# A change to a kernel

A Trainium2 kernel in raw Bass. Each change is traced through the code before it is run; then its result is given, and at the end why.

## The inputs

From the reference program:

~~~python
D_MODEL = 1024
BATCH = 1
SEQ = 256
DEPTH = 1
HEAD_DIM_A = 64
N_HEADS_A = 8
WIDTH_A = N_HEADS_A * HEAD_DIM_A
DILATED_BRANCHES = ((128, 1), (512, 4), (2048, 16))
N_HEADS_B = 8
QK_NOPE_DIM = 64
QK_ROPE_DIM = 32
V_HEAD_DIM = 64
QK_HEAD_DIM_B = QK_NOPE_DIM + QK_ROPE_DIM
Q_LORA_RANK = 768
KV_LORA_RANK = 256
WIDTH_B = N_HEADS_B * V_HEAD_DIM
ROPE_THETA = 10000.0
MIX_WIDTH = WIDTH_A + WIDTH_B
D_FF = 4 * D_MODEL
REL_BUCKETS = 32
REL_MAX_DIST = 2048
Q_BLOCK = 128
EPS = 1e-6
IN_SPLITS = (WIDTH_A, WIDTH_A, WIDTH_A, Q_LORA_RANK, KV_LORA_RANK, QK_ROPE_DIM)
IN_WIDTH = sum(IN_SPLITS)
DEPTH_2 = 2
PLE_DIM = 256
N_HEADS = 16
HEAD_DIM = 64
ATT_DIM = N_HEADS * HEAD_DIM
NSA_KV_HEADS = 4
NSA_KV_DIM = NSA_KV_HEADS * HEAD_DIM
CMP_BLOCK = 32
CMP_STRIDE = 16
CMP_HIDDEN = 256
SEL_BLOCK = 64
SEL_TOPN = 16
WINDOW = 512
NSA_Q_BLOCK = 64
NSA_PROJ = ATT_DIM + 6 * NSA_KV_DIM + 3 * N_HEADS
MOBA_KV_HEADS = 4
MOBA_KV_DIM = MOBA_KV_HEADS * HEAD_DIM
MOBA_BLOCK = 256
def setup_inputs(seed=0):
    out = dict(first_inputs(seed))
    for name, value in second_inputs(seed + 1).items():
        if name != "x":
            out[name + "_2"] = value
    return out
def setup_inputs(seed=0):
    import zlib
    import numpy as np
    out = dict(_drawn_inputs(seed))
    spreads = {}
    factors = {'qnorm_a_g': 4.199,
     'knorm_a_g': 4.011,
     'cq_norm_g': 5.852,
     'ckv_norm_g': 3.437,
     'qnorm_b_g': 3.586,
     'knorm_b_g': 3.232,
     'ln_ple_2': 5.016,
     'a_q_norm_2': 6.274,
     'a_k_norm_2': 4.851,
     'a_ck_pos_2': 7.173,
     'kv_norm_2': 3.31,
     'k_norm_shared_2': 5.31,
     'b_q_norm_2': 5.324,
     'moe_b_group_2': 6.15,
     'moe_b_expert_2': 3.996}
    for name, (base, spread) in spreads.items():
        noise = np.random.default_rng([zlib.crc32(name.encode()), seed]).standard_normal(out[name].shape)
        drawn = base * np.exp(spread * noise) if base else spread * noise
        out[name] = jnp.asarray(drawn.astype(out[name].dtype))
    for name, factor in factors.items():
        out[name] = (out[name] * factor).astype(out[name].dtype)
    return out
~~~

## The kernel

This version passes the check below. Parts that the changes do not touch are left out, as marked.

~~~python
import math
import numpy as np
TOKENS, TILES, P = 256, 2, 128
D_MODEL, KB = 1024, 8
HEADS_A, DIM_A = 8, 64
Q_RANK, KV_RANK, NOPE, ROPE = 768, 256, 64, 32
DIM_B = NOPE + ROPE
IN_WIDTH = 3 * HEADS_A * DIM_A + Q_RANK + KV_RANK + ROPE
NSA_WIDTH = 1024 + 6 * 256 + 48
HEADS, KV_HEADS, DIM = 16, 4, 64
N_CMP, CMP_PAD = 15, 16
EXPERTS, GROUPS, PER_GROUP = 32, 4, 8
# ... lines 13 to 16 left out
UNITS, RAW, UNIT = 32, 3, 3072
# ... lines 18 to 34 left out
def route_table():
    t = np.zeros((P, ROUTE_WIDTH), np.float32)
    def put(name, value, rows=P):
        at, width = ROUTE[name]
        t[:rows, at:at + width] = value
# ... lines 40 to 57 left out
def constant_table():
    t = np.zeros((P, TABLE_WIDTH), np.float32)
    def put(name, value, rows=P):
        at, width = TABLE[name]
        t[:rows, at:at + width] = value.reshape(rows, width)
# ... lines 63 to 90 left out
def build_program(nc, a, out):
# ... lines 92 to 110 left out
    rows = sb("rows", [P, TILES, D_MODEL])
# ... lines 112 to 120 left out
    stat = sb("stat", [P, 1400])
# ... lines 122 to 127 left out
    parts = nc.alloc_sbuf_tensor_at("parts", [P, 2, 2, UNIT], F32R, offset=region + RAW * UNIT * 4)
# ... lines 129 to 184 left out
    rope_tmp = rows[:, 1, 0:512].rearrange("p (x h d) -> p x h d", x=4, h=8)
# ... lines 186 to 222 left out
    x_split, x_high_made = sem("x_split"), sem("x_high_made")
    in_high, in_split, down_high, down_split = (sem(n) for n in ("in_high", "in_split", "down_high", "down_split"))
    cleared = sem("cleared")
    squares_summed, roots_taken, rooted = (sem(n) for n in ("squares_summed", "roots_taken", "rooted"))
# ... lines 227 to 229 left out
    dve_step, pool_step, mix_step = sem("dve_step"), sem("pool_step"), sem("mix_step")
# ... lines 231 to 250 left out
    logits_made, shifted, exped, cw_ready = (sem(n) for n in ("logits_made", "shifted", "exped", "cw_ready"))
# ... lines 252 to 295 left out
        layer = len(unit_at) - 1
# ... lines 297 to 312 left out
    def linear(w, k, n_cols, operand, dest, kind, norm=None, norm_part=0):
# ... lines 314 to 319 left out
        for width in wide:
            group = []
            for t in range(TILES):
                engine = "dve" if kind == "add" or (kind == "copy" and t == 1) else "act"
                took[engine] += 1
                group.append(dict(m=len(lins), width=width, t=t, operand=operand, dest=dest[:, t, c0:c0 + width],
                                  kind=kind, engine=engine, took=took[engine],
                                  scale=norm and norm["parts"][norm_part][3]["scale"][:, t:t + 1],
                                  rooted=norm and norm["rooted"] + norm_part + 1))
# ... lines 329 to 375 left out
    def root(n, dim, n_part=P):
# ... lines 377 to 379 left out
        roots.append(dict(m=len(roots), sum=v[0], root=v[1], mean=v[2], tmp=v[3], first=v[4], scale=v[5], dim=dim))
# ... lines 381 to 383 left out
    def scales(r, lo, n):
        return r["scale"].rearrange("p (t h) -> p t h", t=TILES)[:, :, lo:lo + n]
    norms = []
    def norm(sources):
        n = dict(m=len(norms), parts=[(s, d, w, root(TILES, w)) for s, d, w in sources],
                 sums=sum(len(x["parts"]) for x in norms) * TILES,
                 rooted=sum(len(x["parts"]) for x in norms))
        norms.append(n)
        return n
    n_mix = norm([(h, rows, D_MODEL)])
# ... lines 394 to 396 left out
    n_lat = norm([(proj[:, :, 1536:2304], rows[:, :, 0:Q_RANK], Q_RANK),
                  (proj[:, :, 2304:2560], rows[:, :, Q_RANK:Q_RANK + KV_RANK], KV_RANK)])
# ... lines 399 to 414 left out
    n_ffn = norm([(h, rows, D_MODEL)])
    t_ffn = turn(h, KB, [(x_high, gains["norm_ffn_g"], x_low)])
    units()
    n_nsa = norm([(h, rows, D_MODEL)])
# ... lines 419 to 433 left out
    n_moe, t_moe = [None, None], [None, None]
    n_ple, t_ple, t_embed, l_embed, l_gate = ([None, None] for _ in range(5))
    def moe_and_ple(layer):
        n_moe[layer] = norm([(h, rows, D_MODEL)])
# ... lines 438 to 441 left out
        n_ple[layer] = norm([(h, rows, D_MODEL)])
# ... lines 443 to 446 left out
    n_moba = norm([(h, rows, D_MODEL)])
# ... lines 448 to 467 left out
    def core(heads_here, at, gate=None, add=False):
# ... lines 469 to 511 left out
    def act_norm(act, n):
        for i, (src, dest, width, r) in enumerate(n["parts"]):
# ... lines 514 to 518 left out
    def act_root(act, r):
        nc.scalar.activation(r["root"], r["sum"], ACT.Sqrt, scale=1.0 / r["dim"],
# ... lines 521 to 526 left out
    def dve_root(dve, r, signal=None):
# ... lines 528 to 533 left out
        last = nc.vector.tensor_tensor(r["scale"], r["first"], r["tmp"], ALU.mult)
# ... lines 535 to 538 left out
    def dve_norm(dve, n):
        for i, (src, dest, _, r) in enumerate(n["parts"]):
            dve_root(dve, r, rooted)
# ... lines 542 to 553 left out
    def take_turn(eng, jobs, engine):
        for j in jobs:
# ... lines 556 to 562 left out
            if "heads" in j:
# ... lines 564 to 566 left out
                if engine == "act":
                    last = nc.scalar.copy(to, src) if gain is None else nc.scalar.activation(to, src, ACT.Copy,
                                                                                             scale=gain)
# ... lines 570 to 574 left out
            for d in j["dests"]:
                dest, gain = d[0], d[1]
                if gain is None:
# ... lines 578 to 581 left out
                    elif split:
                        last = nc.vector.tensor_tensor(d[2][:, j["j"]:j["j"] + 2, :], src, to, ALU.subtract)
# ... lines 584 to 586 left out
                for kk in range(2):
                    k = j["j"] + kk
                    src = bank[:, b, kk * 256:kk * 256 + 256]
                    if engine == "act":
                        last = nc.scalar.activation(dest[:, k, :], src, ACT.Copy, scale=gain[:, k:k + 1])
                    elif split:
                        last = nc.vector.scalar_tensor_tensor(out=d[2][:, k, :], in0=src, scalar=gain[:, k:k + 1],
                                                              in1=dest[:, k, :], op0=ALU.mult, op1=ALU.subtract)
# ... lines 595 to 619 left out
    def split(eng, number, engine):
# ... lines 621 to 631 left out
        else:
            eng.wait_ge(weights_high, number + 1)
            nc.vector.tensor_tensor(low, raw_weights, high, ALU.subtract).then_inc(weights_split, 1)
# ... lines 635 to 638 left out
    def take_linear(eng, jobs, engine):
        for group in zip(jobs[0::2], jobs[1::2]):
# ... lines 641 to 643 left out
            for j in group:
# ... lines 645 to 647 left out
                if j["rooted"]:
                    eng.wait_ge(rooted, j["rooted"])
# ... lines 650 to 652 left out
                elif j["kind"] == "gate":
                    nc.scalar.activation(j["dest"], src, ACT.Sigmoid, scale=j["scale"]).then_inc(act_took, 1)
                elif j["rooted"] and engine == "act":
                    nc.scalar.activation(j["dest"], src, ACT.Copy, scale=j["scale"]).then_inc(act_took, 1)
                elif j["rooted"]:
                    nc.vector.tensor_scalar(j["dest"], src, j["scale"], None, ALU.mult).then_inc(dve_took, 1)
# ... lines 659 to 667 left out
    def scale_heads(engine, view, scale, signal):
        n, d = view.shape[2], view.shape[3]
        for t in range(TILES):
            last = engine.tensor_tensor(view[:, t], view[:, t], scale[:, t].unsqueeze(2).to_broadcast([P, n, d]),
# ... lines 672 to 708 left out
    def dve_latent_sums(dve):
# ... lines 710 to 714 left out
        dve_link(dve, nc.vector.tensor_reduce(r_bk["sum"], rows[:, 0, :].rearrange("p (h d) -> p h d", d=64), AX.X,
# ... lines 716 to 832 left out
    def dve_shift_compressed(dve):
# ... lines 834 to 836 left out
        nc.vector.tensor_tensor(rows_, rows_, c_share[:, :].unsqueeze(2).to_broadcast([P, TILES * HEADS, CMP_PAD]),
                                ALU.subtract).then_inc(c_shifted, 1)
# ... lines 839 to 926 left out
    def pe_in(pe, u, i=0):
# ... lines 928 to 931 left out
        for k in range(KB):
            for n, (w, x) in enumerate(((HIGH, x_high), (HIGH, x_low), (LOW, x_high))):
                mm = nc.tensor.matmul(bank[:, b, 0:256], parts[:, u % 2, w, k * P:(k + 1) * P], x[:, k, :],
                                      start=k == 0 and n == 0, stop=k == KB - 1 and n == 2)
        mm.then_inc(hid_made, 1)
    def pe_down(pe, u, i=0):
        pe.wait_ge(down_split, OPEN + u + 1 + i * BODY)
        pe.wait_ge(hid_ready, u + 1 + i * BODY)
        for t in range(TILES):
            for x, w in ((HIGH, HIGH), (HIGH, LOW), (LOW, HIGH)):
                for half in range(2):
                    mm = nc.tensor.matmul(bank[:, 2 * t + half, :], hid_parts[:, u % 2, x, t * P:(t + 1) * P],
                                          parts[:, u % 2, w, 2048 + half * 512:2048 + (half + 1) * 512],
                                          start=False, stop=False, skip_group_check=True)
        mm.then_inc(down_made, 1)
    def pe_units(pe):
        with pe.Fori(0, ROUNDS) as i:
            for u in range(BODY):
                pe_in(pe, u + 1, i)
                pe_down(pe, u, i)
        for u in range(ROUNDS * BODY, UNITS):
            if u + 1 < UNITS:
                pe_in(pe, u + 1)
            pe_down(pe, u)
    def bent_rows(u):
        return junk[:, 256 + (u % 2) * 256:512 + (u % 2) * 256]
    def act_high_in(act, u, i=0):
        act.wait_ge(in_landed[u % RAW], in_landed_at(u) + i * (BODY // RAW * 16))
        nc.scalar.copy(parts[:, u % 2, HIGH, 0:1024], raw[:, u % RAW, 0:1024]).then_inc(in_high, 1)
    def act_high_down(act, u, i=0):
        act.wait_ge(down_landed[u % RAW], down_landed_at(u) + i * (BODY // RAW * 16))
        act.wait_ge(down_made, OPEN + u - 1 + i * BODY)
        nc.scalar.copy(parts[:, u % 2, HIGH, 2048:3072], raw[:, u % RAW, 2048:3072]).then_inc(down_high, 1)
    def act_first_units(act):
        act_high_in(act, 0)
        act_high_down(act, 0)
        act_high_in(act, 1)
    def act_units(act):
        def step(u, i=0, last=UNITS):
            act.wait_ge(hid_made, u + 1 + i * BODY)
            nc.scalar.activation(bent_rows(u), bank[:, 4 + u % 2, 0:256], ACT.Relu).then_inc(bent, 1)
            if u + 2 < last:
                act_high_in(act, u + 2, i)
            if u + 1 < last:
                act_high_down(act, u + 1, i)
        with act.Fori(0, ROUNDS) as i:
            for u in range(BODY):
                step(u, i)
        for u in range(ROUNDS * BODY, UNITS):
            step(u)
    def dve_low_in(dve, u, i=0):
        dve.wait_ge(in_high, u + 1 + i * BODY)
        nc.vector.tensor_tensor(parts[:, u % 2, LOW, 0:1024], raw[:, u % RAW, 0:1024], parts[:, u % 2, HIGH, 0:1024],
                                ALU.subtract).then_inc(in_split, 1)
    def dve_low_down(dve, u, i=0):
        dve.wait_ge(down_high, u + 1 + i * BODY)
        nc.vector.tensor_tensor(parts[:, u % 2, LOW, 2048:3072], raw[:, u % RAW, 2048:3072],
                                parts[:, u % 2, HIGH, 2048:3072], ALU.subtract).then_inc(down_split, 1)
    def dve_units(dve):
        def step(u, i=0):
            dve.wait_ge(bent, u + 1 + i * BODY)
            rows_here = bent_rows(u)
            nc.vector.tensor_tensor(rows_here, rows_here, rows_here, ALU.mult).then_inc(hid_scaled, 1)
            dve.wait_ge(hid_scaled, u + 1 + i * BODY)
            dve.wait_ge(down_made, OPEN + u - 1 + i * BODY)
            nc.vector.tensor_copy(hid_parts[:, u % 2, HIGH, :], rows_here).then_inc(hid_high, 1)
            dve.wait_ge(hid_high, u + 1 + i * BODY)
            nc.vector.tensor_tensor(hid_parts[:, u % 2, LOW, :], rows_here, hid_parts[:, u % 2, HIGH, :],
                                    ALU.subtract).then_inc(hid_ready, 1)
            if u + 2 < UNITS:
                dve_low_in(dve, u + 2, i)
            if u + 1 < UNITS:
                dve_low_down(dve, u + 1, i)
        with dve.Fori(0, ROUNDS) as i:
            for u in range(BODY):
                step(u, i)
        for u in range(ROUNDS * BODY, UNITS):
            step(u)
        r = n_ffn["parts"][0][3]
        dve.wait_ge(rooted, n_ffn["rooted"] + 1)
        dve_link(dve, nc.vector.tensor_tensor(r["mean"], r["scale"], r["scale"], ALU.mult))
        scale = r["mean"]
        dve.wait_ge(down_made, OPEN + UNITS)
        for t in range(TILES):
            for half in range(2):
                cols = h[:, t, half * 512:(half + 1) * 512]
                nc.vector.scalar_tensor_tensor(out=cols, in0=bank[:, 2 * t + half, :], scalar=scale[:, t:t + 1],
                                               in1=cols, op0=ALU.mult, op1=ALU.add).then_inc(units_added, 1)
    def wait_units_added(eng, s):
        eng.wait_ge(units_added, 4 * (s + 1))
    def pool_clear_acc(pool, layer):
        wait_took(pool, l_nsa_o if layer == 0 else l_moba_o)
        nc.gpsimd.memset(acc, 0.0).then_inc(acc_zeroed, 1)
# ... lines 1025 to 1044 stand in the diff
    def pe_route(pe, layer):
        for t in range(TILES):
            for k in range(KB):
                mm = nc.tensor.matmul(bank[:, 0, t * 64:t * 64 + 36], turned_x[:, k, t * P:(t + 1) * P],
                                      route_w[:, layer, k, :], start=k == 0, stop=k == KB - 1)
        mm.then_inc(logits_made, 1)
    def pe_places(pe, layer):
        pe.wait_ge(chosen_made, layer + 1)
        for t in range(TILES):
            mm = nc.tensor.matmul(bank[0:EXPERTS, 1, 0:2], chosen[:, t, :], table_of("ones")[:, 0:2], start=t == 0,
                                  stop=t == 1)
        mm.then_inc(counted, 1)
        nc.tensor.matmul(bank[:, 2, 0:64], table_of("before"), chosen[:, :, :].rearrange("p t e -> p (t e)"), start=True,
                         stop=False, skip_group_check=True)
        nc.tensor.matmul(bank[:, 2, 32:64], table_of("ones"), chosen[:, 0, :], start=False, stop=False,
                         skip_group_check=True)
        pe.wait_ge(counts_ready, layer + 1)
        nc.tensor.matmul(bank[:, 2, 0:64], counts[:, :], table_of("first", EXPERTS), start=False, stop=True,
                         skip_group_check=True)
        nc.tensor.matmul(bank[:, 2, 64:128], counts[:, :], table_of("bounds", EXPERTS), start=True, stop=True,
                         skip_group_check=True).then_inc(slots_made, 1)
    def pe_gather(pe, layer):
        pe.wait_ge(x_split, TILES * (layer + 1))
        pe.wait_ge(place_made, layer + 1)
        for k in range(KB):
            if k >= 4:
                pe.wait_ge(sorted_ready, KB * layer + k - 3)
            for t in range(TILES):
                for x in (high_rows, low_rows):
                    mm = nc.tensor.matmul(bank[:, 4 + k % 4, :], x[:, t, k, :], place[:, t, :],
                                          start=t == 0 and x is high_rows, stop=t == 1 and x is low_rows)
            mm.then_inc(gathered, 1)
    def pe_shares(pe, layer):
        pe.wait_ge(cw_ready, layer + 1)
        for q in range(SORT_TILES):
            for t in range(TILES):
                mm = nc.tensor.matmul(bank[:, 3, q * EXPERTS:(q + 1) * EXPERTS],
                                      place[:, t, q * P:(q + 1) * P].bitcast(F32), cw[:, t, :], start=t == 0,
                                      stop=t == 1)
        mm.then_inc(shares_made, 1)
    def pe_flip_places(pe, layer):
        for q in range(SORT_TILES):
            for t in range(TILES):
                mm = nc.tensor.transpose(bank[:, q // 2, (q % 2) * 256 + t * P:(q % 2) * 256 + (t + 1) * P],
                                         place[:, t, q * P:(q + 1) * P].bitcast(F32), ident)
        mm.then_inc(place_flipped, 1)
    def act_sort(act, layer):
        for k in range(KB):
            act.wait_ge(gathered, KB * layer + k + 1)
            nc.scalar.activation(sorted_x[:, k, :], bank[:, 4 + k % 4, :], ACT.Copy,
                                 scale=gains[f"ln_ffn{layer}"][:, k:k + 1]).then_inc(sorted_ready, 1)
        act.wait_ge(sorted_ready, KB * (layer + 1))
    def act_block_x(act, layer, b):
        if b < EXPERTS:
            at = act.value_load(steps_i[0:1, b:b + 1], min_val=0, max_val=SORT_TILES - 1) * P
        else:
            at = (b - EXPERTS + 1) * P
        nc.scalar.copy(block_x[:, b % 2], sorted_x[:, :, ds(at, P)]).then_inc(ex_copied, 1)
    def act_experts(act, layer):
        first = BLOCKS * layer
        act.wait_ge(steps_ready, layer + 1)
        act_block_x(act, layer, 0)
        act_block_x(act, layer, 1)
        act.wait_ge(place_flipped, layer + 1)
        for half in range(2):
            nc.scalar.copy(place_turned[:, 2 * half:2 * half + 2, :].rearrange("p q n -> p (q n)"),
                           bank[:, half, :]).then_inc(place_kept, 1)
        for b in range(BLOCKS):
            act.wait_ge(ex_up, first + b + 1)
            nc.scalar.activation(silus[:, b % 2, :], bank[:, 4 + b % 2, 0:P], ACT.Silu).then_inc(ex_silu, 1)
            if b + 2 < BLOCKS:
                act_block_x(act, layer, b + 2)
            act.wait_ge(ex_turned, first + b + 1)
            nc.scalar.copy(hidTs[:, b % 2, :], bank[:, 6 + b % 2, 0:P]).then_inc(ex_kept, 1)
        for q in range(SORT_TILES):
            if q == 0:
                act.wait_ge(ex_added, first + BLOCKS)
            nc.scalar.copy(acc_high[:, q, :], acc[:, q * D_MODEL:(q + 1) * D_MODEL]).then_inc(acc_rounded, 1)
    def pe_experts(pe, layer):
        first = BLOCKS * layer
# ... lines 1125 to 1173 left out
    def dve_experts(dve, layer):
# ... lines 1175 to 1200 left out
        for q in range(SORT_TILES):
            dve.wait_ge(acc_rounded, SORT_TILES * layer + q + 1)
            v.tensor_tensor(acc_low[:, q, :], acc[:, q * D_MODEL:(q + 1) * D_MODEL], acc_high[:, q, :],
                            ALU.subtract).then_inc(acc_split, 1)
# ... lines 1205 to 1215 left out
    def dve_route(dve, layer):
# ... lines 1217 to 1223 left out
        scale = n_moe[layer]["parts"][0][3]["scale"]
        dve.wait_ge(logits_made, layer + 1)
        for t in range(TILES):
            link(v.scalar_tensor_tensor(out=rt[:, t, 0:36], in0=bank[:, 0, t * 64:t * 64 + 36], scalar=scale[:, t:t + 1],
                                        in1=route_b[:, layer, :], op0=ALU.mult, op1=ALU.add))
        link(v.tensor_reduce(c1(36), rt[:, :, 0:4], AX.X, ALU.max))
        v.tensor_tensor(rt[:, :, 40:44], rt[:, :, 0:4], wide(c1(36), 4), ALU.subtract).then_inc(shifted, 1)
# ... lines 1231 to 1249 left out
        v.tensor_tensor(rt[:, :, 48:56], rt[:, :, 88:96], wide(c1(46), 8), ALU.subtract).then_inc(shifted, 1)
# ... lines 1251 to 1268 left out
        link(v.tensor_tensor(picks[:, 1], chosen[:, :, :], picks[:, 0], ALU.subtract))
# ... lines 1270 to 1278 left out
                                 [P, 2, TILES, EXPERTS]), ALU.mult))
        link(v.tensor_reduce(slot_of[:, :, :], product, AX.X, ALU.add))
        for t in range(TILES):
            last = v.tensor_scalar(place[:, t, :], table_of("place"), slot_of[:, 0, t:t + 1], None, ALU.is_equal)
        link(last)
        for t in range(TILES):
            last = v.scalar_tensor_tensor(out=place[:, t, :], in0=table_of("place"), scalar=slot_of[:, 1, t:t + 1],
                                          in1=place[:, t, :], op0=ALU.is_equal, op1=ALU.add)
        last.then_inc(place_made, 1)
        link(v.tensor_copy(bounds[:, :, :].rearrange("p a e -> p (a e)"), bank[:, 2, 64:128]))
        starts, ends = bounds[:, 0, :], bounds[:, 1, :]
        link(v.tensor_scalar(home[:, :], starts, 128.0, None, ALU.is_ge))
        for edge in (256.0, 384.0):
            link(v.scalar_tensor_tensor(out=home[:, :], in0=starts, scalar=edge, in1=home[:, :], op0=ALU.is_ge,
                                        op1=ALU.add))
        link(v.tensor_copy(steps_i[:, 0:EXPERTS], home[:, :]))
        def over(x, n):
            return x.unsqueeze(1).to_broadcast([P, n, EXPERTS])
        def along(name, n):
            return table_of(name).unsqueeze(2).to_broadcast([P, n, EXPERTS])
        in0, in1 = (scratch[:, i * 128:i * 128 + 96].rearrange("p (x e) -> p x e", x=EXTRA) for i in (0, 1))
        v.tensor_tensor(in0, over(starts, EXTRA), along("edge", EXTRA), ALU.is_lt)
        link(v.tensor_tensor(in1, over(ends, EXTRA), along("edge", EXTRA), ALU.is_gt))
        link(v.tensor_tensor(in0, in0, in1, ALU.mult))
        link(v.tensor_tensor(in0, in0, over(table_of("expert"), EXTRA), ALU.mult))
        link(v.tensor_reduce(strays[:, :], in0, AX.X, ALU.add))
        v.tensor_copy(steps_i[:, EXPERTS:EXPERTS + EXTRA], strays[:, :]).then_inc(steps_ready, 1)
        v.tensor_tensor(hot1, hot1, wide(c1(57), 8), ALU.mult)
        link(v.tensor_tensor(hot2, hot2, wide(c1(58), 8), ALU.mult))
        link(v.tensor_tensor(hot1, hot1, hot2, ALU.add))
        by_group(cw, hot1).then_inc(cw_ready, 1)
        in0, in1 = (scratch[:, 256 + i * 128:384 + i * 128].rearrange("p (q e) -> p q e", q=SORT_TILES) for i in (0, 1))
        v.tensor_tensor(in0, over(starts, SORT_TILES), along("slot", SORT_TILES), ALU.is_le)
        link(v.tensor_tensor(in1, over(ends, SORT_TILES), along("slot", SORT_TILES), ALU.is_gt))
        link(v.tensor_tensor(in0, in0, in1, ALU.mult))
        dve.wait_ge(shares_made, layer + 1)
        link(v.tensor_tensor(in0, in0, bank[:, 3, 0:128].rearrange("p (q e) -> p q e", q=SORT_TILES), ALU.mult))
        link(v.tensor_tensor(in1, over(home[:, :], SORT_TILES), along("tile", SORT_TILES), ALU.is_equal))
        link(v.tensor_tensor(in1, in1, in0, ALU.mult))
        link(v.tensor_reduce(home_w[:, :], in1.rearrange("p q e -> p e q"), AX.X, ALU.add))
        in1 = scratch[:, 0:96].rearrange("p (x e) -> p x e", x=EXTRA)
        link(v.tensor_tensor(in1, over(home[:, :], EXTRA), along("extra", EXTRA), ALU.is_lt))
        link(v.tensor_tensor(in1, in1, in0[:, 1:SORT_TILES, :], ALU.mult))
        v.tensor_reduce(extra_w[:, :], in1, AX.X, ALU.add).then_inc(masks_ready, 1)
        dve.wait_ge(masks_ready, layer + 1)
    def pe_moe_and_ple(pe, layer):
        wait_took(pe, l_nsa_o if layer == 0 else l_moba_o)
        pe_turn(pe, t_moe[layer])
        wait_turned(pe, t_moe[layer])
        pe_route(pe, layer)
        pe_places(pe, layer)
        pe_gather(pe, layer)
        pe_shares(pe, layer)
        pe_flip_places(pe, layer)
        pe.wait_ge(sorted_ready, KB * (layer + 1))
        pe_experts(pe, layer)
        pe_combine(pe, layer)
        pe_turn(pe, t_embed[layer])
        wait_units_added(pe, layer + 1)
        pe_turn(pe, t_ple[layer])
        wait_turned(pe, t_embed[layer])
        pe_linear(pe, l_embed[layer])
        wait_turned(pe, t_ple[layer])
        pe_linear(pe, l_gate[layer])
    def act_moe_and_ple(act, layer):
        take_turn(act, t_moe[layer], "act")
        act_norm(act, n_moe[layer])
        act_split_rows(act, layer)
        act_route(act, layer)
        act_sort(act, layer)
        act_experts(act, layer)
        split_first(act, l_embed[layer], "act", 0, 2)
        take_turn(act, t_embed[layer], "act")
        split_first(act, l_embed[layer], "act", 2)
        take_turn(act, t_ple[layer], "act")
        take_linear(act, l_embed[layer], "act")
        wait_units_added(act, layer + 1)
        act_norm(act, n_ple[layer])
        take_linear(act, l_gate[layer], "act")
        act.wait_ge(ple_done, 4 * (layer + 1))
# ... lines 1359 to 1365 stand in the diff
        split_first(dve, l_embed[layer], "dve", 0, 2)
        take_turn(dve, t_ple[layer], "dve")
        split_first(dve, l_embed[layer], "dve", 2)
        take_linear(dve, l_embed[layer], "dve")
        wait_units_added(dve, layer + 1)
        dve_norm(dve, n_ple[layer])
        wait_took(dve, l_embed[layer])
        for g in range(2):
            take_linear(dve, l_gate[layer][2 * g:2 * g + 2], "dve")
            cols = slice(g * 512, (g + 1) * 512)
            for t in range(TILES):
                wait_took(dve, l_gate[layer][2 * g + t:2 * g + t + 1])
                nc.vector.tensor_tensor(ple_tmp[:, t, cols], ple_gate[:, t, cols], ple_y[:, t, cols],
                                        ALU.mult).then_inc(gated, 1)
                dve.wait_ge(gated, 4 * layer + 2 * g + t + 1)
                nc.vector.tensor_tensor(h[:, t, cols], h[:, t, cols], ple_tmp[:, t, cols], ALU.add).then_inc(ple_done, 1)
        dve.wait_ge(ple_done, 4 * (layer + 1))
    block = ctx.enter_context(nc.Block())
    def sp_chunk(sp, n):
        c = chunks[n]
        for wait in c["waits"]:
            sp.wait_ge(*wait)
        sp.dma_start(c["view"], c["src"]).then_inc(c["landed"][0], 16)
    @block.sync
    def _(sp):
        for t in range(TILES):
            sp.dma_start(h[:, t, :], a["x"][0, t * P:(t + 1) * P, :]).then_inc(x_loaded, 16)
        for n in range(unit_at[0]):
            sp_chunk(sp, n)
        sp_units(sp)
        for n in range(unit_at[0], unit_at[1]):
            sp_chunk(sp, n)
        sp_experts(sp, 0)
        for n in range(unit_at[1], unit_at[2]):
            sp_chunk(sp, n)
        sp_experts(sp, 1)
        for n in range(unit_at[2], len(chunks)):
            sp_chunk(sp, n)
        for t in range(TILES):
            sp.wait_ge(ple_done, 7 + t)
            sp.dma_start(out[0, t * P:(t + 1) * P, :], h[:, t, :]).then_inc(stored, 16)
        sp.wait_ge(stored, 32)
    @block.gpsimd
    def _(pool):
        steps = [0]
        def link(ins):
            steps[0] += 1
            ins.then_inc(pool_step, 1)
            pool.wait_ge(pool_step, steps[0])
        g = nc.gpsimd
        g.memset(zeros[:, :], 0.0)
        g.memset(kcT[:, 64:], 0.0)
        g.memset(eps[:, :], EPS).then_inc(cleared, 1)
        for dest, src in small:
            pool.dma_start(dest, src, allow_slow_non_contiguous=True).then_inc(small_loaded, 16)
        pool.wait_ge(bias_row_ready, 1)
        pool.dma_start(toep_dram.rearrange("(h p n) -> h p n", h=HEADS_A, p=P),
                       bias_row[:, :].unsqueeze(1).to_broadcast([HEADS_A, P, SPAN])).then_inc(toep_spread, 16)
        pool.wait_ge(toep_spread, 16)
        pool.dma_start(toep[:, :, P:SPAN], bass.AP(toep_dram.tensor, 127, [[SPAN - 1, P], [P * SPAN, HEADS_A], [1, 256]])
                       ).then_inc(toep_ready, 16)
        pool.dma_start(toep[:, :, 0:P], bass.AP(toep_dram.tensor, 255, [[SPAN - 1, P], [P * SPAN, HEADS_A], [1, P]])
                       ).then_inc(toep_ready, 16)
        wait_took(pool, l_ukv)
        pool.wait_ge(squared, 4)
        pool.wait_ge(sums_ready, 1)
        pool.wait_ge(sines_ready, 2)
        wait_small(pool)
        q4, k4, kv4 = heads(qb, 8, 96), heads(kb, 8, 96), heads(kvb, 8, 128)
        sine, cosine = rope[:, 6], rope[:, 7]
        for t in range(TILES):
            g.tensor_tensor(k4[:, t, :, 0:NOPE], kv4[:, t, :, 0:NOPE],
                            gain_bk[:, 0:NOPE].unsqueeze(1).to_broadcast([P, 8, NOPE]), ALU.mult)
            g.tensor_tensor(rope_k[:, t, :], proj[:, t, 2560:2592], gain_bk[:, NOPE:DIM_B], ALU.mult)
            link(g.tensor_tensor(q4[:, t], q4[:, t], gain_bq[:, :].unsqueeze(1).to_broadcast([P, 8, DIM_B]), ALU.mult))
            for x1, x2, n in ((q4[:, t, :, NOPE:NOPE + 16], q4[:, t, :, NOPE + 16:DIM_B], 8),
                              (rope_k[:, t, 0:16].unsqueeze(1), rope_k[:, t, 16:32].unsqueeze(1), 1)):
                cos = cosine[:, t].unsqueeze(1).to_broadcast([P, n, 16])
                sin = sine[:, t].unsqueeze(1).to_broadcast([P, n, 16])
                tmp = rope_tmp[:, :, 0:n, :]
                g.tensor_tensor(tmp[:, 0], x1, cos, ALU.mult)
                g.tensor_tensor(tmp[:, 1], x2, sin, ALU.mult)
                g.tensor_tensor(tmp[:, 2], x2, cos, ALU.mult)
                link(g.tensor_tensor(tmp[:, 3], x1, sin, ALU.mult))
                g.tensor_tensor(x1, tmp[:, 0], tmp[:, 1], ALU.subtract)
                link(g.tensor_tensor(x2, tmp[:, 2], tmp[:, 3], ALU.add))
            link(g.tensor_copy(k4[:, t, :, NOPE:DIM_B], rope_k[:, t].unsqueeze(1).to_broadcast([P, 8, ROPE])))
        pool.wait_ge(scale_ready, 3)
        scale_heads(g, heads(qb, 8, 96), scales(r_bq, 0, 8), pool_scaled)
        scale_heads(g, heads(kb, 8, 96), scales(r_bk, 0, 8), pool_scaled)
        wait_took(pool, l_nsa[:6])
        g.memset(blocks[0], 0.0)
        g.memset(blocks[1], 0.0).then_inc(blocks_cleared, 1)
        for i in range(2):
            for t in range(TILES):
                src = proj[:, t, 1024 + 256 * i:1280 + 256 * i].rearrange("p (g d) -> p g d", d=64)
                last = g.tensor_copy(rows[:, i, t * 512:(t + 1) * 512].rearrange("p (g x d) -> p g x d", g=4, x=2),
                                     src.unsqueeze(2).to_broadcast([P, 4, 2, 64]))
            last.then_inc(doubled, 1)
        pool.wait_ge(scale_ready, 5)
# ... lines 1466 to 1474 stand in the diff
        pe.wait_ge(cleared, 1)
        wait_table(pe)
        pe.wait_ge(x_loaded, 32)
        pe_turn(pe, t_mix)
        wait_turned(pe, t_mix)
        pe_linear(pe, l_in[:4])
        wait_small(pe)
        nc.tensor.matmul(bank[0:HEADS_A, 4, 0:SPAN], rel[:, :], const("onehot", 32), start=True,
                         stop=True).then_inc(bias_row_made, 1)
        for i in range(2):
            mm = nc.tensor.transpose(bank[:, 5, i * 16:(i + 1) * 16], pos_rows[:, i, :], ident[0:16, 0:16])
        mm.then_inc(pos_turned, 1)
        pe_linear(pe, l_in[4:])
        pe.wait_ge(bias_row_ready, 1)
        pe.wait_ge(pos_ready, 1)
        wait_took(pe, l_in)
        pe_turn(pe, t_cq)
        pe_turn(pe, t_ckv)
        wait_turned(pe, t_cq + t_ckv)
        pe_linear(pe, l_uq)
        pe_linear(pe, l_ukv)
        pe.wait_ge(dve_scaled, 2)
        pe_turn(pe, t_a)
        wait_turned(pe, t_a)
        wait_took(pe, l_ukv)
        pe_attention(pe, att_a)
        pe.wait_ge(pool_scaled, 2)
        pe.wait_ge(probT_ready, att_b["first"])
        pe.wait_ge(mixed, att_b["first"] // 4)
        pe_turn(pe, t_b)
        wait_turned(pe, t_b)
        pe_attention(pe, att_b)
        pe.wait_ge(mixed, att_n["first"] // 4)
        pe_turn(pe, t_mix1)
        wait_turned(pe, t_mix1)
        pe_linear(pe, l_o)
        wait_took(pe, l_o)
        pe_turn(pe, t_ffn)
        pe_clear(pe, 0)
        wait_turned(pe, t_ffn)
        pe_in(pe, 0)
        pe_units(pe)
        wait_units_added(pe, 0)
        pe_turn(pe, t_nsa)
        wait_turned(pe, t_nsa)
        pe_linear(pe, l_nsa)
        wait_took(pe, l_nsa)
        for i in range(2):
            pe.wait_ge(doubled, i + 1)
            for gr in range(4):
                for t in range(TILES):
                    mm = nc.tensor.transpose(
                        bank[:, 2 * i + gr // 2, (gr % 2) * 256 + t * P:(gr % 2) * 256 + (t + 1) * P],
                        rows[:, i, t * 512 + gr * P:t * 512 + (gr + 1) * P], ident)
            mm.then_inc(cmp_turned, 1)
        pe.wait_ge(dve_scaled, 3)
        pe_turn(pe, t_nq)
        for i in range(2):
            w1 = cmp_chunks[i]["view"]
            pe.wait_ge(*cmp_chunks[i]["landed"])
            pe.wait_ge(blocks_made, i + 1)
            for j in range(16):
                mm = nc.tensor.matmul(bank[0:64, 2 * i, 0:256], blocks[i][:, j, :, :].rearrange("p g n -> p (g n)"),
                                      w1[:, j, :], start=j == 0, stop=j == 15)
            mm.then_inc(cmp_hid_made, 1)
        pe.wait_ge(pool_scaled, 4)
        pe_turn(pe, t_nk)
        for i in range(2):
            pe.wait_ge(gelu_done, i + 1)
            for c in range(2):
                mm = nc.tensor.transpose(bank[:, 2 * i + 1, c * 64:(c + 1) * 64], hid_rows[:, i, c * P:(c + 1) * P],
                                         ident[0:64, 0:64])
            mm.then_inc(hid_turned, 1)
        for i in range(2):
            pe.wait_ge(hid_kept, i + 1)
            for gr in range(4):
                for c in range(2):
                    mm = nc.tensor.matmul(bank[0:CMP_PAD, 2 * i, gr * 64:(gr + 1) * 64],
                                          cmp_hid[:, i, c, gr * CMP_PAD:(gr + 1) * CMP_PAD], cmp_w2[:, i, c, :],
                                          start=c == 0, stop=c == 1)
# ... lines 1555 to 1595 left out
    def _(act):
# ... lines 1597 to 1620 left out
        for t in range(TILES):
            squares(rows[:, t], proj[:, t, 0:1024], last=t == 1)
# ... lines 1623 to 1630 left out
        for t in range(TILES):
            squares(rows[:, 0, t * 512:(t + 1) * 512].rearrange("p (h d) -> p h d", d=64),
# ... lines 1633 to 1699 left out
        for g in range(2):
# ... lines 1701 to 1703 left out
            for t in range(TILES):
                squares(rows[:, g, t * 512:(t + 1) * 512], moba_q[:, t, g * 512:(g + 1) * 512], last=t == 1)
# ... lines 1706 to 1719 left out
    def _(dve):
# ... lines 1721 to 1749 left out
        link(v.tensor_scalar(rope[:, 1], rope[:, 1], magic, None, ALU.subtract))
# ... lines 1751 to 1763 left out
        v.tensor_reduce(r_a["sum"], rows[:, :, :].rearrange("p t (h d) -> p (t h) d", d=64), AX.X,
# ... lines 1765 to 1830 left out
        v.tensor_tensor(cmp_kv[:, 0], cmp_kv[:, 0], r_kc["scale"].unsqueeze(2).to_broadcast([CMP_PAD, 4, 64]),
# ... lines 1832 to 1862 left out
        for g in range(2):
# ... lines 1864 to 1866 left out
            v.tensor_reduce(r_mq[g]["sum"], rows[:, g, :].rearrange("p (h d) -> p h d", d=64), AX.X,
# ... lines 1868 to 1908 left out
~~~

## The check

Each version is built for the chip and then run in the instruction-level simulator with its race detector on. The run must end, and the outputs must be finite and agree with the reference within bounds. A version can fail by a data race, a semaphore race, a deadlock, NaN or inf, wrong values, a read of memory that it has not written, or a refusal by the build. The simulator fills memory that was never written with NaN and refuses most reads of bytes that still belong to an earlier tile. The race detector takes semaphore waits and drains, with what follows from them, as order. Queue order serves between TensorE's matmuls and transposes, except in the row-tile case below; on another engine it does not order a compute instruction's write after an earlier compute instruction's read, whatever the distance. It also counts as data races, when nothing orders them, two engines on one PSUM bank and 32-partition quadrant, reads included; two matmuls from different row tiles of one tiling mode into one bank and quadrant; and two Pool instructions in which different Q7 cores both read or both write the same 16 partitions, the cores being counted from each operand's start partition. A wait on an engine's compute instruction covers its earlier compute instructions. Most reads of SBUF or PSUM bytes last written under another tensor's name are refused, padding included.

## Change 1, to the kernel above

~~~diff
--- before.py
+++ after.py
@@ -1025,20 +1025,19 @@
     def by_chunk(x, t):
         return x[:, t, :].rearrange("p (c k) -> p k c", k=KB)
     high_rows = x_high[:, :, :].rearrange("p k n -> p (k n)").rearrange("p (t k c) -> p t k c", t=TILES, k=KB)
+    full_rows = rows[:, :, :].rearrange("p t (k c) -> p t k c", k=KB)
     low_rows = x_low[:, :, :].rearrange("p k n -> p (k n)").rearrange("p (t k c) -> p t k c", t=TILES, k=KB)
     def act_split_rows(act, layer):
         r = n_moe[layer]["parts"][0][3]
         act.wait_ge(rooted, n_moe[layer]["rooted"] + 1)
         for t in range(TILES):
+            nc.scalar.activation(full_rows[:, t], by_chunk(h, t), ACT.Copy, scale=r["scale"][:, t:t + 1])
             nc.scalar.activation(high_rows[:, t], by_chunk(h, t), ACT.Copy,
                                  scale=r["scale"][:, t:t + 1]).then_inc(x_high_made, 1)
-    def dve_split_rows(dve, layer):
-        r = n_moe[layer]["parts"][0][3]
-        dve.wait_ge(rooted, n_moe[layer]["rooted"] + 1)
-        for t in range(TILES):
-            dve.wait_ge(x_high_made, TILES * layer + t + 1)
-            nc.vector.scalar_tensor_tensor(out=low_rows[:, t], in0=by_chunk(h, t), scalar=r["scale"][:, t:t + 1],
-                                           in1=high_rows[:, t], op0=ALU.mult, op1=ALU.subtract).then_inc(x_split, 1)
+    def pool_split_rows(pool, layer):
+        for t in range(TILES):
+            pool.wait_ge(x_high_made, TILES * layer + t + 1)
+            nc.gpsimd.tensor_tensor(low_rows[:, t], full_rows[:, t], high_rows[:, t], ALU.subtract).then_inc(x_split, 1)
     def table_of(name, n=P):
         at, width = ROUTE[name]
         return routes[0:n, at:at + width]
@@ -1359,7 +1358,7 @@
     def dve_moe_and_ple(dve, layer):
         take_turn(dve, t_moe[layer], "dve")
         dve_norm(dve, n_moe[layer])
-        dve_split_rows(dve, layer)
+        dve.wait_ge(rooted, n_moe[layer]["rooted"] + 1)
         dve_route(dve, layer)
         dve_experts(dve, layer)
         take_turn(dve, t_embed[layer], "dve")
@@ -1466,9 +1465,11 @@
         scale_heads(g, nks, scales(r_nk, 0, 4), pool_scaled)
         scale_heads(g, nkw, scales(r_nk, 4, 4), pool_scaled)
         pool_clear_acc(pool, 0)
+        pool_split_rows(pool, 0)
         pool.wait_ge(scale_ready, 6)
         scale_heads(g, mk, scales(r_mk, 0, 4), pool_scaled)
         pool_clear_acc(pool, 1)
+        pool_split_rows(pool, 1)
     @block.tensor
     def _(pe):
         pe.sem_inc(down_made, OPEN)
~~~

### Trace

**Step 1. The hunks in order.**
- Hunk 1a adds `full_rows`, a view of `rows` shaped [128, 2, 8, 128].
- Hunk 1b adds to `act_split_rows` one ScalarE write per tile into `full_rows[:, t]`, before the `high_rows` write that increments `x_high_made`.
- Hunk 1c replaces `dve_split_rows` with `pool_split_rows`: Pool waits on `x_high_made`, reads `full_rows` and `high_rows`, writes `low_rows` (bytes of `x_low`), and increments `x_split`.
- Hunk 2 drops the DVE split and leaves a DVE wait on `rooted`.
- Hunk 3 calls `pool_split_rows` after each `pool_clear_acc`.
- No PSUM bank changes.

**Step 2. Shapes and the value.** `by_chunk(h, t)` turns 1024 columns into k = 8 by c = 128 with c stepping 8 elements. `full_rows[:, t]` is 8 by 128, contiguous: k = 0 at columns 0..127, k = 7 at 896..1023. `high_rows[:, t]` takes 1024 of the 2048 elements of `x_high`, also 8 by 128. Element (k, c) is h[8c + k] in all three. The old low part was h*scale - high in one VectorE instruction. The new one is fp32(h*scale) stored, minus high. The Copy activation computes scale*in in FP32, so the stored number is the one that high was rounded from. Values agree to fp32 rounding.

**Step 3. Is the new Pool instruction legal?** Both inputs and the output are in SBUF and start at partition 0; none is in PSUM, which Pool may not touch. `rows` is allocated apart from `x_low`, and input and output do not overlap. The allocation lines giving the dtypes of `x_high` and `x_low` are left out. The printed `parts` is F32R, and mixed fp32 and F32R subtraction is already used on VectorE. The Trainium skill does not say whether Pool treats F32R differently. Its "GPSIMD Engine Reference" says that the ordinary elementwise path computes in fp32, which suffices for this subtraction. No printed line makes the operand illegal; a small doubt remains.

**Step 4. Does the ScalarE write into `rows` meet an earlier access?** Just before, `act_norm(act, n_moe[layer])` uses `rows` as its destination, the source list being `[(h, rows, D_MODEL)]`. Its body is partly left out. Then `act.wait_ge(rooted, n_moe[layer]["rooted"] + 1)` waits for the DVE scale. That scale uses `r["root"]`, which ScalarE makes from `r["sum"]`, the result of the squares. The `rooted` wait is therefore behind the squares, and the write over `rows` is ordered after them. Anything older that used `rows` (PE transposes of the doubled keys, Pool's `doubled` copies, DVE reductions) already had to be finished before the squares overwrote the same 8 KiB. The new write covers exactly those bytes.

**Step 5. Does Pool see `full_rows`?** Layer 0, t = 0: ScalarE writes `full_rows[:, 0]` with no increment, then `high_rows[:, 0]` with `.then_inc(x_high_made, 1)`, making 1. Pool waits for 0 + 0 + 1 = 1. A wait on an engine's compute instruction covers its earlier compute instructions, so both writes are visible. For t = 1 the value is 2. For layer 1 the waits are 3 and 4, after 2 left by layer 0. ScalarE's t = 1 writes hit the other half of both buffers, so they do not meet Pool's t = 0 reads.

**Step 6. Is `x_low` free when Pool writes it?** Formerly the writer was DVE, which had its own history with those bytes. Pool's history needs its own proof. `pool_clear_acc` begins with `wait_took(pool, l_nsa_o if layer == 0 else l_moba_o)`. Took means VectorE has drained the output projection from PSUM, which follows its PE matmuls; PE reads of `x_low` before that are therefore finished, as are the DVE turns which those matmuls waited for. In parallel PE runs `pe_route`, which reads `turned_x`. Could `turned_x` be a view of `x_low`? In the old version DVE wrote `x_low` after `rooted` without waiting for `logits_made`, so such aliasing would already have raced in a version stated to pass. The Pool write has no earlier freedom: it also comes after `rooted`, through `x_high_made`.

**Step 7. Readers and reuse after Pool.** `pe_gather` has `pe.wait_ge(x_split, TILES * (layer + 1))`: 2 in layer 0, 4 in layer 1. Pool makes exactly 1, 2, then 3, 4, and is the only printed incrementer. A later write of `rows` is `act_norm(act, n_ple[layer])`. Before it, `act_sort` waits for `gathered`, which PE raises after its `x_split` wait, so Pool's reads are finished. MoBA's `squares(rows[:, g, ...` comes later still. `x_low` is rewritten by later turns, which follow PE's gather and the experts; DVE reaches those after expert work and the `acc_rounded` waits, so Pool's write and PE's reads are behind it.

**Step 8. Waits lost on DVE.** The removed block held `rooted` and two `x_high_made` waits. `rooted` is put back before `dve_route`, whose `scale` operand needs it. Did `x_high_made` protect anything else? DVE first writes `rt` after `logits_made`, and ScalarE's split reads only `h` and its scale and writes `rows` and `x_high`. DVE changes `h` much later, after the experts. `act_route` follows `act_split_rows` on ScalarE, so once DVE waits for the exponentials it is again behind the split. Some `dve_route` lines are left out; the printed early writes touch none of these buffers.

**Step 9. Can Pool now block?** Layer 0: Pool raises `acc_zeroed`, then waits for ScalarE's split. That split needs the turn, squares and root, none of which needs a later Pool instruction. PE needs `x_split`, now issued before Pool's `scale_ready` 6 wait for MoBA keys. That wait concerns work after layer 0. In layer 1 the split is Pool's last work. No cycle appears.

**Step 10. Pool neighbours.** The memset of `acc` precedes a subtraction on other buffers. If `acc` overlapped `rows`, the earlier squares would already conflict with the unordered memset. For t = 0 and t = 1 each Q7 core handles its own 16 partitions, since all operands start at partition 0. `scale_heads` on `mk` follows the split without sharing `rows` or `x_low` in the printed uses.

**Step 11. Weighing.** No fault is found. The riskiest new access is Pool's write of `x_low` together with its read of `rows`. `wait_took` plus `pool.wait_ge(x_high_made, ...)` closes its front, and `pe.wait_ge(x_split, ...)` its back. The remaining risk is the unseen dtype handling on Pool and unseen aliases. The forecast is a pass.

Verdict before the run: it passes the check (chance of passing: 86 in 100).

### Result

The version passed the check.

## Why change 1 passed

A near version failed with a data race:

~~~text
RaceCondition: Single-core race (core 0)
READ(stat) without proper synchronization with prior op WRITE(stat) which is DVE instruction #641, but this READ is only synchronized with DVE instructions through #640.
Prior Instruction I-9552 : DVE TensorTensor wait:S[dve_step]>=81 out=[dt.float32@stat_set+766:[[1400, 128], [1, 2]]] in=[dt.float32@stat_set+764:[[1400, 128], [1, 2]], dt.float32@stat_set+762:[[1400, 128], [1, 2]]] op=AluOpType.mult  update:S[rooted]++1
[cut]
~~~

From that version to this one:

~~~diff
--- before.py
+++ after.py
@@ -1359,4 +1359,5 @@
         take_turn(dve, t_moe[layer], "dve")
         dve_norm(dve, n_moe[layer])
+        dve.wait_ge(rooted, n_moe[layer]["rooted"] + 1)
         dve_route(dve, layer)
         dve_experts(dve, layer)
~~~

The easiest place to break was the scale that `dve_root` leaves in `stat`. Its last instruction is `nc.vector.tensor_tensor(r["scale"], r["first"], r["tmp"], ALU.mult)`, signalled on `rooted`. `dve_norm` shows no wait for that signal afterwards. The removed `dve_split_rows` carried one, so DVE's later reads of the scale in `dve_route` were covered. Moving the split to Pool removes it; `dve.wait_ge(rooted, n_moe[layer]["rooted"] + 1)` before `dve_route` puts it back.

The near version differs by exactly that line. Its message names the prior write, a DVE `TensorTensor` mult into `stat` at +766 that updates `rooted`, DVE #641, and says the read is ordered only through #640. The reader is cut; likely it is the first `scalar_tensor_tensor` with `scalar=scale[:, t:t + 1]`. Its `logits_made` wait does not help, because no printed line makes `pe_route` wait for `rooted`.

The deciding rule follows from the message together with the repair, since the printed part does not name the reader's engine but a wait on DVE alone mends it: DVE program order alone does not cover a read after a write. The vector-engine skill page agrees, having measured a fresh per-partition scalar read stale by the next DVE instruction.

Pool's new reads are held by `x_high_made`, whose increment follows both ScalarE writes, and PE's reads of the low part by `x_split`.

The trace in hindsight. Step 8 decided it: it listed the waits that left with the removed block and noted that `rooted` returns before the `scale` operand is read. The counts hold: `x_high_made` waits 1, 2, 3, 4; `x_split` 2 and 4; `rows` 2 x 1024 x 4 = 8192 bytes. Step 3 rests on dtype lines left out, Step 4 on the body of `act_norm`, Steps 6 and 10 on possible aliases, Step 8 on unseen parts of `act_route` and `dve_route`. The pass settles that the build accepts the Pool operands and that the detector finds no race over `rows`, `x_low` or `acc`; it settles nothing about the chip.

To carry over. When work moves from one engine to another, list every wait in the removed block and check which later reads on the old engine relied on it, including reads of a value that the engine itself wrote, such as a per-partition scale.
